# A change to a kernel

A Trainium2 kernel in raw Bass. Each change is traced through the code before it is run; then its result is given, and at the end why.

## The inputs

From the reference program:

~~~python
D_MODEL = 1024
BATCH = 1
SEQ = 256
DEPTH = 1
N_MEM = 256
EPS = 1e-6
FOX_HEADS = 8
FOX_HEAD_DIM = 64
FOX_WIDTH = FOX_HEADS * FOX_HEAD_DIM
Q_BLOCK = 128
GDN_HEADS = 4
GDN_HEAD_DIM = 128
GDN_WIDTH = GDN_HEADS * GDN_HEAD_DIM
CONV_WIDTH = 4
CHUNK = 64
MIX_WIDTH = FOX_WIDTH + GDN_WIDTH
IN_PROJ_SIZES = (FOX_WIDTH, FOX_WIDTH, FOX_WIDTH, FOX_HEADS,
                 GDN_WIDTH, GDN_WIDTH, GDN_WIDTH, GDN_WIDTH, GDN_HEADS, GDN_HEADS)
IN_PROJ_WIDTH = sum(IN_PROJ_SIZES)
SPLIT_POINTS = tuple(np.cumsum(IN_PROJ_SIZES)[:-1].tolist())
MEM_HEADS = 4
MEM_HEAD_DIM = D_MODEL // MEM_HEADS
D_FF = 2816
FFN_RESIDUAL_WEIGHT = 0.5
CONV_WIDTH_2 = D_MODEL
CONV_TAPS = 31
DIFF_HEADS = 8
DIFF_HEAD_DIM = 64
DIFF_V_DIM = 2 * DIFF_HEAD_DIM
QK_WIDTH = DIFF_HEADS * 2 * DIFF_HEAD_DIM
ATTN_WIDTH = DIFF_HEADS * DIFF_V_DIM
ROPE_THETA = 500000.0
ROPE_DIM = DIFF_HEAD_DIM // 4
IN_SIZES = (CONV_WIDTH_2, CONV_WIDTH_2, QK_WIDTH, QK_WIDTH, ATTN_WIDTH, D_MODEL, D_MODEL)
def setup_inputs(seed=0):
    out = dict(first_inputs(seed))
    for name, value in second_inputs(seed + 1).items():
        if name != "x":
            out[name + "_2"] = value
    return out
def setup_inputs(seed=0):
    import zlib
    import numpy as np
    out = dict(_drawn_inputs(seed))
    spreads = {}
    factors = {'ffn1_post_norm': 3.338,
     'gdn_out_norm': 3.304,
     'mix_post_norm': 2.901,
     'mem_pre_norm': 3.858,
     'mem_kv_norm': 2.733,
     'mem_post_norm': 3.343,
     'ffn2_pre_norm': 4.346,
     'ffn2_post_norm': 6.842,
     'norm1_g_2': 6.874,
     'conv_dw_b_2': 64.0,
     'conv_ln_g_2': 43.695,
     'conv_ln_b_2': 64.0,
     'b_pw2_2': 64.0,
     'q_norm_g_2': 8.0,
     'k_norm_g_2': 8.0,
     'lambda_q1_2': 64.0,
     'lambda_k1_2': 64.0,
     'lambda_q2_2': 8.0,
     'lambda_k2_2': 8.0,
     'subln_g_2': 39.775,
     'norm2_g_2': 6.784,
     'router_bias_2': 8.0}
    for name, (base, spread) in spreads.items():
        noise = np.random.default_rng([zlib.crc32(name.encode()), seed]).standard_normal(out[name].shape)
        drawn = base * np.exp(spread * noise) if base else spread * noise
        out[name] = __import__('jax').numpy.asarray(drawn.astype(out[name].dtype))
    for name, factor in factors.items():
        out[name] = (out[name] * factor).astype(out[name].dtype)
    return out
~~~

## The kernel

This version passes the check below. Parts that the changes do not touch are left out, as marked.

~~~python
from contextlib import ExitStack
import math
import numpy as np
import concourse.bass as bass
from concourse import mybir
F32 = mybir.dt.float32
F32R = mybir.dt.float32r
I32 = mybir.dt.int32
ALU = mybir.AluOpType
ACT = mybir.ActivationFunctionType
AX = mybir.AxisListType
P = 128
D = 1024
DC = D // P
S = 256
T = S // P
EPS = 1e-6
D_FF = 2816
FB = 256
NF = D_FF // FB
N_EXP = 64
NS = 4
SLOT = DC * 512 + 2 * D
LOADS = 3
PEEL = 2
STAGES = "ABCDEF"
NEG = -1e30
LEVELS = 6
ARENA = 16448
class Steps:
    def __init__(self, eng, own):
        self.eng, self.own, self.count = eng, own, {}
    def __call__(self, ins, sem=None):
        sem = self.own if sem is None else sem
        self.count[sem.name] = self.count.get(sem.name, 0) + 1
# ... lines 36 to 39 left out
        self.eng, self.full, self.free, self.n = eng, full, free, 0
    def fill(self):
        if self.n >= 8:
            self.eng.wait_ge(self.free, self.n - 7)
        self.n += 1
        return (self.n - 1) % 8
    def take(self):
        self.n += 1
        self.eng.wait_ge(self.full, self.n)
        return (self.n - 1) % 8
# ... lines 50 to 65 left out
def program(nc, A, out, ctx):
    sems = {}
    def sem(name):
        if name not in sems:
            sems[name] = ctx.enter_context(nc.semaphore(name))
        return sems[name]
    def sb(name, shape, dt=F32):
        return ctx.enter_context(nc.sbuf_tensor(name, shape, dt))
    ring = [sb(f"ring{i}", [P, SLOT]) for i in range(NS)]
    wide = [r[:, 0:DC * 512].rearrange("p (c n) -> p c n", c=DC) for r in ring]
    down = [r[:, DC * 512:SLOT].rearrange("p (f n) -> p f n", f=2) for r in ring]
    h = sb("h", [P, T, D])
    xn = sb("xn", [P, T, D])
    xT = sb("xT", [P, DC, S])
    ident = sb("ident", [P, P])
    tri1 = sb("tri1", [P, 2 * P])
    tri, ones = tri1[:, 0:P], tri1[:, P:2 * P]
# ... lines 83 to 87 left out
    earlier = sb("earlier", [P, 8, 8])
# ... lines 89 to 91 left out
    sm = sb("sm", [P, 528])
    gainb = [sb(f"gainb{i}", [P, D]) for i in range(2)]
    preg = sb("preg", [P, 5, DC])
    arena = sb("arena", [P, ARENA])
    ps = [ctx.enter_context(nc.psum_tensor(f"bank{i}", [P, 512], F32)) for i in range(8)]
    hybrid_gates = nc.dram_tensor("hybrid_gates", [2, P, T, D], F32).ap()
    def view(t, start, shape):
        v = t[:, start:start + int(np.prod(shape))]
        names = "abcd"[:len(shape)]
        if len(shape) > 1:
            v = v.rearrange(f"p ({' '.join(names)}) -> p {' '.join(names)}",
                            **{k: s for k, s in zip(names, shape)})
        return v
    def carve(start, *shape):
        end = start + int(np.prod(shape))
        assert end <= ARENA, (start, shape)
        return view(arena, start, shape), end
    def every(ap, *shape):
        for _ in shape:
            ap = ap.unsqueeze(1)
        return ap.to_broadcast([ap.shape[0], *shape, ap.shape[-1]])
    def along(ap, n):
        ap = ap.unsqueeze(len(ap.shape))
        return ap.to_broadcast([*ap.shape[:-1], n])
    psum_full, psum_free = sem("psum_full"), sem("psum_free")
    loaded = [sem(f"slot_loaded{i}") for i in range(NS)]
    v_step, a_step, g_step = sem("vector_step"), sem("scalar_step"), sem("gpsimd_step")
# ... lines 119 to 125 left out
    release = []
# ... lines 127 to 161 left out
        def pass_on(self, n):
            for _ in range(n):
                self.q.n += 1
                passed.append(((self.q.n - 1) % 8, self.q.n))
            self.do.count[psum_free.name] = self.do.count.get(psum_free.name, 0) + n
# ... lines 167 to 188 left out
        def take(self):
            b, full = passed[self.own]
            self.own += 1
            self.eng.wait_ge(psum_full, full)
            return b
# ... lines 194 to 224 left out
        part = {1.0: eps, 0.5: eps4}[weight]
# ... lines 226 to 332 left out
        for _ in range(2):
# ... lines 334 to 350 left out
        how = "(c p) n -> p c n" if natural else "(p c) n -> p c n"
        return weight(name).rearrange(how, c=DC)[:, :, lo:lo + n]
# ... lines 353 to 355 left out
        def load(self, parts):
            b = self.block
            self.block += 1
            if b >= NS:
                self.eng.wait_ge(*release[b - NS])
            pairs = parts(b % NS)
            assert len(pairs) == LOADS
            for dst, src in pairs:
                self.eng.dma_start(dst, src).then_inc(loaded[b % NS], 16)
# ... lines 365 to 393 left out
        return [sem(f"{tag}_{x}") for x in ("gu_full", "silu_set", "hidden_set", "down_done")]
# ... lines 395 to 420 left out
        gu_full, _, hidden_set, down_done = ff_sems(tag)
        _, low_set = ff_weight_sems(tag)
        assert pe.q.n % 8 == 4
        def second(a, j, first, last):
            b = a + NS * j
            pe.eng.wait_ge(hidden_set, 2 * b + 2)
            pe.eng.wait_ge(low_set[2], b + 1)
            for f in range(2):
                for t in range(T):
                    for i, (w, x) in enumerate(PAIRS):
                        for m in range(2):
                            ins = pe.eng.matmul(
                                ff_bank(t, m)[:], ff_h[x][:, a % 2, f, t * P:(t + 1) * P],
                                (last_down if last else ff_w[2])[w][:, f, m * 512:(m + 1) * 512],
                                start=first and f == 0 and i == 0,
                                stop=last and f == 1 and i == 2, skip_group_check=True)
            ins.then_inc(down_done, 1)
# ... lines 438 to 470 left out
        gu_full, silu_set, hidden_set, down_done = ff_sems(tag)
        high_set, _ = ff_weight_sems(tag)
# ... lines 473 to 494 left out
    def vec_ff(v, tag, n, base, gate_loaded=None):
        _, silu_set, hidden_set, down_done = ff_sems(tag)
# ... lines 497 to 534 left out
        base = []
# ... lines 536 to 584 left out
    STAGE_PARTS = {"A": dense("ffn1", 0, True), "D": dense("ffn2", 4, False)}
    FH, FD = 8, 64
    GH, GD, CH = 4, 128, 64
# ... lines 588 to 597 left out
    def mixer():
# ... lines 599 to 610 left out
        softT, _ = carve(0, 3 * FH, P)
# ... lines 612 to 652 left out
        def pe_part(pe):
# ... lines 654 to 771 left out
            for n in range(chunks):
# ... lines 773 to 797 left out
                ins.then_inc(psum_full, 1)
# ... lines 799 to 1052 left out
    def memory():
        MH, HC = 4, 2
# ... lines 1055 to 1072 left out
        def vec_squares(v):
            v.eng.wait_ge(loaded[mem_block[0] % NS], 16 * LOADS * (mem_block[0] // NS + 1))
# ... lines 1075 to 1101 left out
        def pe_part(pe):
# ... lines 1103 to 1113 left out
            for t in range(T):
                for hd in range(0, MH, 2):
# ... lines 1116 to 1121 left out
                    ins.then_inc(psum_full, 1)
            for t in range(T):
                pe.get()
                for hd in range(0, MH, 2):
# ... lines 1126 to 1131 left out
                    ins.then_inc(psum_full, 1)
            pe.get()
            for c in range(0, DC, 2):
# ... lines 1135 to 1140 left out
                ins.then_inc(psum_full, 1)
# ... lines 1142 to 1147 left out
            def take(dst, n):
                for c in range(0, DC, 2):
                    b = v.q.take()
                    do(e.tensor_copy(dst[:, c:c + 2, :], view(ps[b], 0, (2, S))), psum_free)
# ... lines 1152 to 1213 left out
    SHIFT1, SCALE1, GATE1, SHIFT2, SCALE2, GATE2 = range(6)
    parts_E = xT[:].rearrange("p (n k) s -> p n (k s)", n=4)
    group_heads = sb("group_heads", [P, 1])
    BIAS0 = ARENA - D
    bias_rows, _ = carve(BIAS0, D)
# ... lines 1219 to 1223 left out
    def pe_mod_parts(pe, which, halves=(0, 1)):
        for n in halves:
            w = wide[pe.slot()]
            b = pe.q.fill()
            for c in range(DC):
                k = c % GROUPS4
                rows = slice(32 * k, 32 * (k + 1))
                ins = pe.eng.matmul(ps[b][rows, :], cT[:, c:c + 1].to_broadcast([P, 32]),
                                    w[:, c, :], start=c < GROUPS4, stop=c >= DC - GROUPS4)
            ins.then_inc(psum_full, 1)
            pe.released()
    def pe_mod_sums(pe, which, parts, halves=(0, 1)):
        for n in halves:
# ... lines 1237 to 1240 left out
            pe.eng.matmul(ps[b][:], group_heads[:].to_broadcast([P, P]), parts[:, n, :],
                          start=False, stop=True).then_inc(psum_full, 1)
    def pe_mod(pe, which, parts, halves=(0, 1)):
        pe_mod_parts(pe, which, halves)
        pe_mod_sums(pe, which, parts, halves)
# ... lines 1246 to 1252 left out
    def vec_mod_parts(v, parts, halves=(0, 1)):
        for n in halves:
            b = v.q.take()
            v.do(v.eng.tensor_copy(parts[:, n, :], ps[b][:]), psum_free)
            v.feed()
# ... lines 1258 to 1265 left out
    def vec_ada_norm(v, scale, shift):
# ... lines 1267 to 1276 left out
        v.eng.sem_inc(gain_used, 1)
# ... lines 1278 to 1285 left out
    def vec_gated_product(v, bank, gate):
        for t in range(T):
            tiles = [bank(t, n) for n in range(2)]
            for n in range(2):
                at = slice(n * 512, (n + 1) * 512)
# ... lines 1291 to 1293 left out
    def hybrid():
        TAPS, MAPS, HD, HEADS = 31, 16, 64, 8
# ... lines 1296 to 1344 left out
        def pool_part(eng, g, gains_before):
# ... lines 1346 to 1350 left out
            eng.dma_start(bias_rows[6:7], A["b_pw2_2"]).then_inc(bias_loaded, 16)
# ... lines 1352 to 1354 left out
        def pe_part(pe):
            mm, tr = pe.eng.matmul, pe.eng.transpose
# ... lines 1357 to 1364 left out
            ins.then_inc(psum_full, 1)
# ... lines 1366 to 1373 left out
            for t in range(T):
                for c in range(0, DC, 4):
# ... lines 1376 to 1379 left out
                    ins.then_inc(psum_full, 1)
# ... lines 1381 to 1390 left out
            for t in range(T):
                kw = (t + 1) * P
                for maps in bank_heads(t, MAPS):
# ... lines 1394 to 1399 left out
                    ins.then_inc(psum_full, 1)
            for t in range(T):
                pe.get()
                blocks = [(hd, k) for hd in range(HEADS) for k in range(t + 1)]
                for i in range(0, len(blocks), 4):
# ... lines 1405 to 1408 left out
                    ins.then_inc(psum_full, 1)
                pe.get()
                for h0 in range(0, HEADS, 4):
# ... lines 1412 to 1417 left out
                    ins.then_inc(psum_full, 1)
# ... lines 1419 to 1423 left out
        def vec_part(v):
            e, do = v.eng, v.do
            tt, ts, cp, stt = e.tensor_tensor, e.tensor_scalar, e.tensor_copy, \
# ... lines 1427 to 1444 left out
            left = 2 * math.pi
            for bits in (2.0 ** -5, 2.0 ** -15, None):
                part = float(np.float32(left)) if bits is None else round(left / bits) * bits
# ... lines 1448 to 1450 left out
            top = float(np.nextafter(np.float32(math.pi), np.float32(0)))
# ... lines 1452 to 1485 left out
            for i in range(2):
                at = slice(i * T, (i + 1) * T)
# ... lines 1488 to 1589 left out
            e.sem_inc(arena_free, 1)
        def act_part(a):
# ... lines 1592 to 1601 left out
            for i in range(3):
                for n in range(2):
                    for t in range(T):
# ... lines 1605 to 1608 left out
                        f(dst, src, ACT.Copy).then_inc(psum_free, 1)
# ... lines 1610 to 1650 left out
        def sp_part(sp):
# ... lines 1652 to 1660 left out
        return (pe_part, vec_part, act_part, sp_part), pool_part
    if "E" in STAGES:
# ... lines 1663 to 1688 stand in the diff
            return parts_at(name, "arena", start, *shape), start + n
        e = 0
        tok_high, e = rounded("tokens_high", e, T, DC, P)
# ... lines 1692 to 1705 stand in the diff
        own, e = carve(e, 2, 2)
        sh_sg, e = carve(e, 2, S)
        sh_hid, e = carve(e, 2, S)
        router, e = carve(e, DC, N_EXP)
        gate2 = gainb[(len(gain_order)) % 2][:]
        scale2, e = carve(e, D)
        shift2, e = carve(e, D)
        gates, e = carve(e, T, N_EXP)
        scores, e = carve(e, T, N_EXP)
        choice, e = carve(e, T, N_EXP)
        left, e = carve(e, T, N_EXP)
        best, e = carve(e, T, GROUPS, 8)
        more, e = carve(e, T, GROUPS, GROUPS)
# ... lines 1719 to 1753 stand in the diff
        def pool_part(eng, g, load_bias):
            if not load_bias:
                eng.wait_ge(arena_free, 1)
            if load_bias:
# ... lines 1758 to 1760 left out
                eng.dma_start(bias_rows[6:7], A["b_pw2_2"]).then_inc(bias_loaded, 16)
# ... lines 1762 to 1765 left out
        def pe_part(pe):
            mm, tr, wait = pe.eng.matmul, pe.eng.transpose, pe.eng.wait_ge
# ... lines 1768 to 1773 left out
            for t in range(T):
                for c in range(DC):
                    ins = mm(ps[b][:, t * N_EXP:(t + 1) * N_EXP], xT[:, c, t * P:(t + 1) * P],
                             router[:, c, :], start=c == 0, stop=c == DC - 1)
# ... lines 1778 to 1794 stand in the diff
                        ins = mm(ps[2 * t + n][:], sh_hid[:, f, t * P:(t + 1) * P],
                                 down[s][:, f, n * 512:(n + 1) * 512], start=f == 0, stop=False,
                                 skip_group_check=True)
                return ins
            def pick(q, k):
                bank = ps[6 + k % 2]
                for n in range(2):
                    c = 2 * k + n
                    for t in range(T):
                        for x, part in enumerate((tok_high, tok_low)):
                            ins = mm(bank[:, n * 256:(n + 1) * 256], part[:, t, c, :],
                                     picks[q % 2][:, t].rearrange("p m s -> p (m s)"),
                                     start=t == 0 and x == 0, stop=t == T - 1 and x == 1)
# ... lines 1808 to 1819 stand in the diff
                wait(seated_set, i + 1)
                for t in range(T):
                    for n in range(2):
# ... lines 1823 to 1892 stand in the diff
                for j in range(2):
# ... lines 1894 to 1915 stand in the diff
            vec_ada_norm(v, scale2, shift2)
            vec_mod_parts(v, parts_F, (0,))
# ... lines 1918 to 1920 left out
            cp(gate2[:, 0:512], ps[b][:]).then_inc(psum_free, 1)
# ... lines 1922 to 1925 left out
            do(tt(tok_low[:], xn[:].rearrange("p t (q c) -> p t c q", c=DC),
                  tok_high[:].bitcast(F32), ALU.subtract), tokens_low_set)
            b = v.q.take()
# ... lines 1929 to 1934 stand in the diff
            do(ts(seat[:, 1, :, 0], seat[:, 0, :, 0], float(P), None, ALU.add))
            v.answer()
# ... lines 1937 to 1951 left out
            for t in range(T):
                by_group = choice[:, t].rearrange("p (g e) -> p g e", g=GROUPS)
                do(tt(by_group, by_group, along(rank[:, t], PER), ALU.add))
# ... lines 1955 to 2025 stand in the diff
                    do(tt(y_low[:, n, :], ps[6 + n][:], y_high[:, n, :].bitcast(F32),
                          ALU.subtract), y_low_set)
            wait(routed_done, 1)
            vec_gated_product(v, ff_bank, gate2)
        def act_part(a):
# ... lines 2031 to 2035 left out
               tokens_high_set)
# ... lines 2037 to 2042 stand in the diff
            def pack(n):
                q, k = n // 4, n % 4
                wait(pick_full, n + 1)
                do(f(packed[q % 2][:, 2 * k:2 * k + 2, :], view(ps[6 + k % 2], 0, (2, 256)),
# ... lines 2047 to 2057 stand in the diff
                    wait(y_full, 2 * i + n + 1)
                    do(f(y_high[:, n, :], ps[6 + n][:], ACT.Copy), y_high_set)
        def sp_part(sp):
# ... lines 2061 to 2063 left out
            wait = sp.eng.wait_ge
            gu = A["w_exp_gu_2"].rearrange("l e (p c) n -> (l e) p c n", c=DC)
            dn = A["w_exp_down_2"].rearrange("l e (f p) n -> (l e) p f n", p=P)
            sg_ = weight("w_sh_gu_2").rearrange("(p c) n -> p c n", c=DC)
# ... lines 2068 to 2113 stand in the diff
    def _(eng):
        pe = Pe(eng)
        eng.wait_ge(consts, 1)
        for i, (pe_part, _, _, _) in enumerate(stages):
# ... lines 2118 to 2122 left out
    def _(eng):
# ... lines 2124 to 2127 left out
        for i, (_, vec_part, _, _) in enumerate(stages):
# ... lines 2129 to 2133 left out
    def _(eng):
# ... lines 2135 to 2138 left out
        for i, (_, _, act_part, _) in enumerate(stages):
# ... lines 2140 to 2149 left out
    def _(eng):
        g = Steps(eng, g_step)
        def select(ap, pattern, base, mult, op, fill):
            g(eng.affine_select(out=ap, in_=ap, pattern=pattern, compare_op=op, fill=fill,
                                base=base, channel_multiplier=mult))
        half = slice(0, P // 2)
# ... lines 2156 to 2163 left out
        eng.sem_inc(consts, 1)
# ... lines 2165 to 2180 left out
        for k in range(LEVELS):
            w = 1 << k
            part = levels[:, k, :].rearrange("p (i c) -> p i c", c=2 * w)[:, :, w:2 * w]
# ... lines 2184 to 2191 stand in the diff
        for k, name in enumerate(gain_order):
            if k >= 2:
# ... lines 2194 to 2201 left out
    def _(eng):
        sp = Sp(eng)
        eng.dma_start(h[:], A["x"].rearrange("b (t p) d -> p (b t) d", p=P)).then_inc(x_loaded, 16)
        for _, _, _, sp_part in stages:
# ... lines 2206 to 2219 left out
~~~

## The check

Each version is built for the chip and then run in the instruction-level simulator with its race detector on. The run must end, and the outputs must be finite and agree with the reference within bounds. A version can fail by a data race, a semaphore race, a deadlock, NaN or inf, wrong values, a read of memory that it has not written, or a refusal by the build. The simulator fills memory that was never written with NaN and refuses most reads of bytes that still belong to an earlier tile.

## Change 1, to the kernel above

~~~diff
--- before.py
+++ after.py
@@ -1663,26 +1663,10 @@
         STAGE_PARTS["E"], pool_E = hybrid()
     def experts():
         GROUPS, PER, TOP_GROUPS, SCALE = 8, 8, 4, 2.5
-        SEATS, OVER, PAIRED = 64, 32, 2
-        COLS = N_EXP + OVER
-        NPAIR = COLS // 2
-        NQUAD = COLS // 4
-        AHEAD = 2
-        LATE = [(13 * x) % OVER for x in range(OVER)]
-        quads, one, two = [], 0, 0
-        for q in range(NQUAD):
-            late = 0 if q < AHEAD else \
-                (q - AHEAD + 1) * OVER // (NQUAD - AHEAD) - (q - AHEAD) * OVER // (NQUAD - AHEAD)
-            first = slice(0, 4, 2) if late == 2 else slice(0, 4 - late)
-            after = slice(1, 4, 2) if late == 2 else slice(4 - late, 4)
-            quads.append((one, 4 - late, first, N_EXP + two, late, after))
-            one, two = one + 4 - late, two + late
-        assert (one, two) == (N_EXP, OVER)
-        column = [0] * COLS
-        for q, (c0, n0, at0, c1, n1, at1) in enumerate(quads):
-            for c, n, at in ((c0, n0, at0), (c1, n1, at1)):
-                for k, m in enumerate(range(4)[at][:n]):
-                    column[4 * q + m] = c + k
+        SEATS, LANES, STEPS = 32, 4, 32
+        COLS = LANES * STEPS
+        NOCT = STEPS // 2
+        ROUND = 1.5 * 2 ** 23
         def rounded(name, start, *shape):
             n = int(np.prod(shape))
             assert start + n <= ARENA
@@ -1692,14 +1676,16 @@
         tok_low, e = rounded("tokens_low", e, T, DC, P)
         picks, seated, y_high = [None] * 2, [None] * 2, None
         for i in range(2):
-            picks[i], e = rounded(f"picks{i}", e, T, 4, SEATS)
+            picks[i], e = rounded(f"picks{i}", e, T, 2 * LANES, SEATS)
             seated[i], e = rounded(f"seated{i}", e, S)
+        tables0 = e
         y_high, e = rounded("y_high", e, 2, 512)
         y_low, e = rounded("y_low", e, 2, 512)
         sg, e = carve(e, 256)
         hid, e = carve(e, 256)
         hidT, e = carve(e, 2, P)
         turn, e = carve(e, T, COLS)
+        turn64, e = carve(e, T, N_EXP)
         seat, e = carve(e, T, COLS, 2)
         count1, e = carve(e, P)
         token1, e = carve(e, S)
@@ -1719,35 +1705,46 @@
         bias64, e = carve(e, N_EXP)
         parts_F, e = carve(e, 2, 512)
         assert e <= BIAS0
-        turnT = view(arena, BIAS0, (S,))
-        gatesT = view(arena, BIAS0 + S, (S,))
-        late_of = view(arena, BIAS0 + 2 * S, (OVER,))
-        before = view(arena, BIAS0 + 2 * S + OVER, (OVER,))
-        late_turn = view(arena, BIAS0 + 2 * S + 2 * OVER, (OVER,))
+        ties, x = carve(tables0, N_EXP)
+        order, x = carve(x, N_EXP)
+        number, x = carve(x, N_EXP + 2)
+        block, x = carve(x, 2, STEPS, LANES)
+        under, x = carve(x, 2, STEPS, LANES)
+        blocks, x = carve(x, 2, STEPS, LANES)
+        again, x = carve(x, STEPS, LANES)
+        offset, x = carve(x, STEPS, LANES)
+        turnT, x = carve(x, S)
+        gatesT, x = carve(x, S)
+        assert x <= tables0 + 2 * D
         gsum, rank, total = view(sm, 0, (T, GROUPS)), view(sm, 16, (T, GROUPS)), \
             view(sm, 32, (T,))
-        many, blocks, upto, since = (view(sm, 40 + 2 * i, (2,)) for i in range(4))
-        late_rows = view(sm, 48, (OVER,))
-        late_no = sb("late_block_numbers", [P, OVER])
-        live = sb("block_has_tokens", [1, COLS], I32)
-        late_expert = sb("late_block_expert", [1, OVER], I32)
+        upto, since, share, start = view(sm, 40, (4,)), view(sm, 44, (1,)), view(sm, 45, (1,)), \
+            view(sm, 46, (2,))
+        rows = view(sm, 64, (2 * COLS,))
+        expert_at = sb("block_expert", [1, COLS], I32)
+        fresh = sb("block_is_new", [1, COLS], I32)
         packed = [x[:].rearrange("p a b -> p (a b)").rearrange("p (c n) -> p c n", c=DC)
                   for x in (xn, xT)]
         router_loaded = sem("router_loaded")
         tokens_high_set, tokens_low_set = sem("tokens_high_set"), sem("tokens_low_set")
         shared_full, shared_silu = sem("shared_gu_full"), sem("shared_silu_set")
         shared_hid, shared_done = sem("shared_hidden_set"), sem("shared_down_done")
-        mask_set, rank_full = sem("expert_mask_set"), sem("expert_rank_full")
-        tables_set, tables_full = sem("late_tables_set"), sem("late_tables_full")
-        late_full, late_set, live_set = sem("late_full"), sem("late_set"), sem("live_set")
+        gate2_parts_set = sem("gate2_parts_set")
+        mask_set, counts_full, rank_full = sem("expert_mask_set"), sem("counts_full"), \
+            sem("expert_rank_full")
+        order_set, order_full = sem("expert_order_set"), sem("expert_order_full")
+        blocks_set, experts_full, experts_set = sem("blocks_set"), sem("block_experts_full"), \
+            sem("block_experts_set")
+        turns_set, gates_set, tables_full = sem("turns_set"), sem("gates_set"), sem("tables_full")
+        tables_set, seats_full = sem("tables_set"), sem("block_seats_full")
         picks_set, pick_full, packed_set = sem("picks_set"), sem("pick_full"), sem("packed_set")
         own_full, own_set, seated_set = sem("own_full"), sem("own_set"), sem("seated_set")
-        gu_full, silu_set, hid_set = sem("pair_gu_full"), sem("pair_silu_set"), sem("pair_hid_set")
-        hidT_full, hidT_set = sem("pair_hidT_full"), sem("pair_hidT_set")
-        y_full, y_high_set, y_low_set = sem("pair_y_full"), sem("y_high_set"), sem("y_low_set")
+        gu_half, gu_full = sem("step_gu_half"), sem("step_gu_full")
+        silu_set, hid_set = sem("step_silu_set"), sem("step_hid_set")
+        hidT_full, hidT_set = sem("step_hidT_full"), sem("step_hidT_set")
+        y_full, y_high_set, y_low_set = sem("step_y_full"), sem("y_high_set"), sem("y_low_set")
         routed_done = sem("routed_done")
-        gu_in = [sem(f"expert_gu_in{i}") for i in range(NS)]
-        down_in = [sem(f"expert_down_in{i}") for i in range(NS)]
+        first_in, second_in, down_in = (sem(f"expert_{x}_in") for x in ("first", "second", "down"))
         base = []
         def slot_of(k):
             return (base[0] + 1 + k) % NS
@@ -1778,17 +1775,23 @@
             mm(ps[b][:, 128:256], ones, tri, start=True, stop=True)
             ins = mm(ps[b][:, 256:258], tri, ones[:, 0:2], start=True, stop=True)
             ins.then_inc(psum_full, 1)
-            pe_mod(pe, GATE2, parts_F, (1,))
+            pe_mod_parts(pe, GATE2, (1,))
+            wait(gate2_parts_set, 1)
+            b = pe.q.fill()
+            mm(ps[b][:], ident[:, GATE2:GATE2 + 1].to_broadcast([P, P]), bias_rows[:, 512:D],
+               start=True, stop=False)
+            mm(ps[b][:], group_heads[:].to_broadcast([P, P]), parts_F[:, 1, :], start=False,
+               stop=True).then_inc(psum_full, 1)
             pe.q.emptied()
             base.append(pe.block)
             s = pe.slot()
-            for f in range(2):
-                for k in range(2):
-                    for c in range(DC):
-                        at = slice((2 * k + f) * P, (2 * k + f + 1) * P)
-                        ins = mm(ps[4 + f][:, k * S:(k + 1) * S], wide[s][:, c, at], xT[:, c, :],
-                                 start=c == 0, stop=c == DC - 1)
-                ins.then_inc(shared_full, 1)
+            def shared_gu(f, k):
+                for c in range(DC):
+                    at = slice((2 * k + f) * P, (2 * k + f + 1) * P)
+                    ins = mm(ps[4 + f][:, k * S:(k + 1) * S], wide[s][:, c, at], xT[:, c, :],
+                             start=c == 0, stop=c == DC - 1)
+                if k:
+                    ins.then_inc(shared_full, 1)
             def shared_down(t):
                 for f in range(2):
                     for n in range(2):
@@ -1808,12 +1811,10 @@
                 ins.then_inc(pick_full, 1)
             def owners(i):
                 for t in range(T):
-                    for g in range(2):
-                        r = slice(SEATS * g, SEATS * (g + 1))
-                        m = 2 * (i % 2) + g
-                        ins = mm(ps[4 + i % 2][r, 256:258],
-                                 picks[i // 2 % 2][:, t, m, :].bitcast(F32),
-                                 seat[:, t, column[2 * i + g], :], start=t == 0, stop=t == T - 1)
+                    for g in range(LANES):
+                        ins = mm(ps[4 + i % 2][SEATS * g:SEATS * (g + 1), 256:258],
+                                 picks[i // 2 % 2][:, t, LANES * (i % 2) + g, :].bitcast(F32),
+                                 seat[:, t, LANES * i + g, :], start=t == 0, stop=t == T - 1)
                 ins.then_inc(own_full, 1)
             def scatter(i):
                 wait(y_low_set, 2 * (i + 1))
@@ -1823,70 +1824,79 @@
                         for part in (y_high, y_low):
                             ins = mm(ps[2 * t + n][:], seated[i % 2][:, t * P:(t + 1) * P],
                                      part[:, n, :], start=False,
-                                     stop=i == NPAIR - 1 and part is y_low, skip_group_check=True)
+                                     stop=i == STEPS - 1 and part is y_low, skip_group_check=True)
                 return ins
+            few = slice(0, N_EXP)
+            shared_gu(0, 0)
             wait(mask_set, 1)
+            for t in range(T):
+                mm(ps[7][:, 128:192], ones, left[:, t], start=t == 0, stop=t == T - 1)
+            for t in range(T):
+                ins = mm(ps[7][few, 192:194], left[:, t], ones[:, 0:2], start=t == 0,
+                         stop=t == T - 1)
+            ins.then_inc(counts_full, 1)
             mm(ps[7][:, 0:64], tri, left[:, 0], start=True, stop=True)
             mm(ps[7][:, 64:128], tri, left[:, 1], start=True, stop=False)
-            mm(ps[7][:, 64:128], ones, left[:, 0], start=False, stop=True)
-            for t in range(T):
-                mm(ps[7][:, 128:192], ones, left[:, t], start=t == 0, stop=t == T - 1)
-            for t in range(T):
-                ins = mm(ps[7][0:N_EXP, 192:194], left[:, t], ones[:, 0:2], start=t == 0,
-                         stop=t == T - 1)
-            ins.then_inc(rank_full, 1)
+            mm(ps[7][:, 64:128], ones, left[:, 0], start=False, stop=True).then_inc(rank_full, 1)
+            wait(order_set, 1)
+            mm(ps[7][few, 200:202], order[few], number[few, N_EXP:N_EXP + 2], start=True, stop=True)
+            mm(ps[7][few, 202:204], ones[few, few], number[few, N_EXP:N_EXP + 2], start=True,
+               stop=True).then_inc(order_full, 1)
+            wait(turns_set, 1)
+            for t in range(T):
+                tr(ps[6][few, t * P:(t + 1) * P], turn64[:, t], ident[:])
+            wait(blocks_set, 1)
+            mm(ps[7][0:32, 256:512], seat[few, 0, 0, 0:1].to_broadcast([N_EXP, 32]),
+               blocks[few].rearrange("p a b c -> p (a b c)"), start=True, stop=True)\
+                .then_inc(experts_full, 1)
+            shared_gu(0, 1)
+            wait(gates_set, 1)
+            for t in range(T):
+                ins = tr(ps[6][few, S + t * P:S + (t + 1) * P], gates[:, t, :], ident[:])
+            ins.then_inc(tables_full, 1)
+            shared_gu(1, 0)
+            wait(tables_set, 1)
+            now, shift = (x.rearrange("p b c -> p (b c)") for x in (blocks[few, 0], offset[few]))
+            for t in range(T):
+                at = slice(t * P, (t + 1) * P)
+                mm(ps[6][:, at], turnT[few, at], now, start=True, stop=False)
+                mm(ps[6][:, at], ones[few], shift, start=False, stop=True)
+                ins = mm(ps[6][:, S + t * P:S + (t + 1) * P], gatesT[few, at], now, start=True,
+                         stop=True)
+            ins.then_inc(seats_full, 1)
+            shared_gu(1, 1)
             wait(shared_hid, 2)
             shared_down(0)
-            wait(tables_set, 1)
-            mm(ps[7][0:N_EXP, 200:202], tri[0:N_EXP, 0:N_EXP], blocks[0:N_EXP], start=True,
-               stop=True)
-            for t in range(T):
-                tr(ps[6][0:N_EXP, t * P:(t + 1) * P], turn[:, t, 0:N_EXP], ident[:])
-                ins = tr(ps[6][0:N_EXP, S + t * P:S + (t + 1) * P], gates[:, t, :], ident[:])
-            ins.then_inc(tables_full, 1)
             shared_down(1).then_inc(shared_done, 1)
             release.append((shared_done, 1))
-            pe.block += COLS
-            wait(tables_set, 2)
-            few = slice(0, N_EXP)
-            for t in range(T):
-                at = slice(256 + t * OVER, 256 + (t + 1) * OVER)
-                mm(ps[7][:, at], turnT[few, t * P:(t + 1) * P], late_of[few], start=True, stop=False)
-                mm(ps[7][:, at], ones[few], late_turn[few], start=False, stop=True)
-                at = slice(320 + t * OVER, 320 + (t + 1) * OVER)
-                mm(ps[7][:, at], gatesT[few, t * P:(t + 1) * P], late_of[few], start=True, stop=True)
-            mm(ps[7][0:32, 384:384 + OVER], seat[few, 0, 0, 0:1].to_broadcast([N_EXP, 32]), late_of[few],
-               start=True, stop=True).then_inc(late_full, 1)
             wait(tokens_high_set, 1)
             wait(tokens_low_set, 1)
             wait(picks_set, 1)
             owners(0)
             for k in range(4):
-                if k % 2:
-                    wait(late_set, 1)
                 if k >= 2:
                     wait(packed_set, k - 1)
                 pick(0, k)
-            for i in range(NPAIR):
+            lanes = [slot_of(g) for g in range(LANES)]
+            for i in range(STEPS):
                 q, half = i // 2, i % 2
-                slots = [slot_of(2 * i + g) for g in range(2)]
-                use = [(2 * i + g) // NS + 1 for g in range(2)]
-                for g in range(2):
-                    wait(gu_in[slots[g]], 32 * use[g])
+                more = q + 1 < NOCT
                 wait(packed_set, 4 * (q + 1))
                 wait(own_set, i + 1)
-                for c in range(DC):
-                    for g in range(2):
-                        at = half * P + g * SEATS
-                        ins = mm(ps[4 + half][SEATS * g:SEATS * (g + 1), :],
-                                 packed[q % 2][:, c, at:at + SEATS], wide[slots[g]][:, c, :],
-                                 start=c == 0, stop=c == DC - 1, skip_group_check=True)
-                ins.then_inc(gu_full, 1)
+                for part, arrived, read in ((0, first_in, gu_half), (4, second_in, gu_full)):
+                    wait(arrived, 16 * LANES * (i + 1))
+                    for c in range(part, part + 4):
+                        for g, s in enumerate(lanes):
+                            at = half * P + g * SEATS
+                            ins = mm(ps[4 + half][SEATS * g:SEATS * (g + 1), :],
+                                     packed[q % 2][:, c, at:at + SEATS], wide[s][:, c, :],
+                                     start=c == 0, stop=c == DC - 1, skip_group_check=True)
+                    ins.then_inc(read, 1)
                 if i:
                     scatter(i - 1)
-                if i + 1 < NPAIR:
+                if i + 1 < STEPS:
                     owners(i + 1)
-                if q + 1 < NQUAD:
+                if more:
                     wait(picks_set, q + 2)
                     pick(q + 1, 2 * half)
                 wait(hid_set, i + 1)
@@ -1894,22 +1904,21 @@
                     ins = tr(ps[4 + half][:, j * P:(j + 1) * P], hid[:, j * P:(j + 1) * P],
                              ident[:])
                 ins.then_inc(hidT_full, 1)
-                if q + 1 < NQUAD:
+                if more:
                     pick(q + 1, 2 * half + 1)
-                for g in range(2):
-                    wait(down_in[slots[g]], 16 * use[g])
+                wait(down_in, 16 * LANES * (i + 1))
                 wait(hidT_set, i + 1)
                 for n in range(2):
-                    if q + 1 < NQUAD:
+                    if more:
                         wait(packed_set, 4 * (q + 1) + 2 * half + n + 1)
                     for j in range(2):
-                        for g in range(2):
+                        for g, s in enumerate(lanes):
                             r = slice(SEATS * g, SEATS * (g + 1))
                             ins = mm(ps[6 + n][r, :], hidT[:, j, r],
-                                     down[slots[g]][:, j, n * 512:(n + 1) * 512],
+                                     down[s][:, j, n * 512:(n + 1) * 512],
                                      start=j == 0, stop=j == 1, skip_group_check=True)
                     ins.then_inc(y_full, 1)
-            scatter(NPAIR - 1).then_inc(routed_done, 1)
+            scatter(STEPS - 1).then_inc(routed_done, 1)
         def vec_part(v):
             e, do, wait = v.eng, v.do, v.eng.wait_ge
             tt, ts, cp = e.tensor_tensor, e.tensor_scalar, e.tensor_copy
@@ -1929,6 +1938,7 @@
             do(cp(left, view(ps[b], 0, (T, N_EXP))))
             do(cp(count1, ps[b][:, 128:256]))
             do(cp(seat[:, 0, :, 0], ps[b][:, 256:257].to_broadcast([P, COLS])), psum_free)
+            v.pass_on(2)
             v.ask()
             do(cp(token1[:, 0:P], count1))
             do(ts(token1[:, P:S], count1, float(P), None, ALU.add))
@@ -1955,71 +1965,81 @@
                 do(e.max(best[:, t, 0, :], choice[:, t]))
                 do(e.match_replace(left[:, t], best[:, t, 0, :], choice[:, t], 2 * NEG))
             do(tt(left, left, choice, ALU.not_equal), mask_set)
+            few = slice(0, N_EXP)
+            of = number[few, N_EXP:N_EXP + 1]
+            wait(counts_full, 1)
+            do(ts(number[few], ps[7][few, 128:194], 1.0 / SEATS, 0.5 - 0.5 / SEATS, ALU.mult,
+                  ALU.add))
+            do(ts(number[few], number[few], ROUND, None, ALU.add))
+            do(ts(number[few], number[few], -ROUND, None, ALU.add))
+            do(e.scalar_tensor_tensor(ties[few], number[few, 0:N_EXP], of, tri[few, few],
+                                      ALU.is_equal, ALU.mult))
+            do(e.scalar_tensor_tensor(order[few], number[few, 0:N_EXP], of, ties[few],
+                                      ALU.is_lt, ALU.add), order_set)
+            wait(rank_full, 1)
+            do(tt(turn64, view(ps[7], 0, (T, N_EXP)), left, ALU.mult), turns_set)
+            wait(order_full, 1)
+            do(cp(upto[few], ps[7][few, 200:204]))
+            do(ts(share[few], upto[few, 2:3], 1.0 / COLS, None, ALU.mult))
+            do(tt(since[few], upto[few, 0:1], of, ALU.subtract))
+            place = count1[few].rearrange("p (g s) -> p s g", g=LANES)
+            for x in range(2):
+                do(ts(start[few, x:x + 1], share[few], -1.0 - x, 0.5 / COLS - 0.5, ALU.mult,
+                      ALU.add))
+                do(ts(block[few, x], place, share[few], start[few, x:x + 1], ALU.mult, ALU.add))
+            do(ts(block[few], block[few], ROUND, None, ALU.add))
+            do(ts(block[few], block[few], -ROUND, None, ALU.add))
+            do(ts(under[few], block[few], upto[few, 0:1], None, ALU.is_lt))
+            do(e.scalar_tensor_tensor(blocks[few], block[few], since[few], under[few],
+                                      ALU.is_ge, ALU.mult), blocks_set)
             do(tt(gates, scores, left, ALU.mult))
             do(e.tensor_reduce(total, gates, AX.X, ALU.add))
             do(e.reciprocal(total, total))
             do(ts(total, total, SCALE, None, ALU.mult))
-            do(tt(gates, gates, along(total, N_EXP), ALU.mult))
-            do(cp(seat[:, :, 0:N_EXP, 1], gates))
-            vec_mod_parts(v, parts_F, (1,))
-            b = v.q.take()
-            do(cp(gate2[:, 512:D], ps[b][:]), psum_free)
-            for f in range(2):
-                wait(shared_silu, f + 1)
-                do(tt(sh_hid[:, f], sh_sg[:, f], ps[4 + f][:, S:2 * S], ALU.mult), shared_hid)
+            do(tt(gates, gates, along(total, N_EXP), ALU.mult), gates_set)
+            wait(experts_full, 1)
+            do(cp(rows[0:1], ps[7][0:1, 256:512]))
+            do(ts(expert_at[:], rows[0:1, 0:COLS], -1.0, 0.0, ALU.add, ALU.max))
+            do(tt(rows[0:1, 0:COLS], rows[0:1, 0:COLS], rows[0:1, COLS:2 * COLS], ALU.subtract))
+            do(ts(fresh[:], rows[0:1, 0:COLS], 0.0, None, ALU.not_equal), experts_set)
+            do(tt(again[few], block[few, 0], block[few, 1], ALU.is_equal))
+            do(ts(offset[few], block[few, 0], since[few], -float(SEATS), ALU.subtract, ALU.mult))
+            do(e.scalar_tensor_tensor(offset[few], again[few], -4.0 * S, offset[few],
+                                      ALU.mult, ALU.add))
+            do(tt(offset[few], offset[few], blocks[few, 0], ALU.mult))
+            wait(tables_full, 1)
+            do(cp(turnT[few], ps[6][few, 0:S]))
+            do(cp(gatesT[few], ps[6][few, S:2 * S]), tables_set)
             def choose(q):
-                c0, n0, at0, c1, n1, at1 = quads[q]
+                at = slice(2 * LANES * q, 2 * LANES * (q + 1))
                 for t in range(T):
-                    for c, n, at in ((c0, n0, at0), (c1, n1, at1)):
-                        if n:
-                            last = t == T - 1 and (c == c1 or not n1)
-                            do(tt(picks[q % 2][:, t, at, :], every(count1[:, 0:SEATS], n),
-                                  along(turn[:, t, c:c + n], SEATS), ALU.is_equal),
-                               picks_set if last else None)
+                    do(tt(picks[q % 2][:, t], every(count1[:, 0:SEATS], 2 * LANES),
+                          along(turn[:, t, at], SEATS), ALU.is_equal),
+                       picks_set if t == T - 1 else None)
             def seats(i):
                 wait(own_full, i + 1)
                 do(cp(own[:, i % 2], ps[4 + i % 2][:, 256:258]), own_set)
                 do(ts(seated[i % 2][:], token1, own[:, i % 2, 0:1], None, ALU.is_equal),
                    seated_set)
-            wait(rank_full, 1)
-            do(tt(turn[:, :, 0:N_EXP], view(ps[7], 0, (T, N_EXP)), left, ALU.mult))
-            do(ts(live[:, 0:N_EXP], ps[7][0:1, 128:192], 0.5, None, ALU.is_gt), live_set)
-            few = slice(0, N_EXP)
-            do(cp(many[few], ps[7][few, 192:194]))
-            do(ts(blocks[few], many[few], SEATS + 0.5, None, ALU.is_gt))
-            for k in (2, 3):
-                do(e.scalar_tensor_tensor(blocks[few], many[few], k * SEATS + 0.5, blocks[few],
-                                          ALU.is_gt, ALU.add), tables_set if k == 3 else None)
+            wait(seats_full, 1)
+            do(cp(turn, view(ps[6], 0, (T, COLS))))
+            do(cp(seat[:, :, :, 1], view(ps[6], S, (T, COLS))))
             choose(0)
-            wait(tables_full, 1)
-            do(cp(upto[few], ps[7][few, 200:202]))
-            do(tt(since[few], upto[few], blocks[few], ALU.subtract))
-            do(ts(late_of[few], late_no[few], upto[few, 0:1], None, ALU.is_lt))
-            do(ts(before[few], late_no[few], since[few, 0:1], None, ALU.is_lt))
-            do(tt(late_of[few], late_of[few], before[few], ALU.subtract))
-            do(ts(late_turn[few], late_no[few], since[few, 0:1], 1.0, ALU.subtract, ALU.add))
-            do(ts(late_turn[few], late_turn[few], -float(SEATS), None, ALU.mult))
-            do(tt(late_turn[few], late_turn[few], late_of[few], ALU.mult))
-            do(cp(turnT[few], ps[6][few, 0:S]))
-            do(cp(gatesT[few], ps[6][few, S:2 * S]), tables_set)
+            for f in range(2):
+                wait(shared_silu, f + 1)
+                do(tt(sh_hid[:, f], sh_sg[:, f], ps[4 + f][:, S:2 * S], ALU.mult), shared_hid)
             choose(1)
-            wait(late_full, 1)
-            do(cp(turn[:, :, N_EXP:COLS], view(ps[7], 256, (T, OVER))))
-            do(cp(seat[:, :, N_EXP:COLS, 1], view(ps[7], 320, (T, OVER))))
-            do(cp(late_rows[0:1], ps[7][0:1, 384:384 + OVER]))
-            do(ts(live[:, N_EXP:COLS], late_rows[0:1], 0.5, None, ALU.is_gt))
-            do(ts(late_expert[:], late_rows[0:1], -1.0, 0.0, ALU.add, ALU.max), late_set)
             seats(0)
-            for i in range(NPAIR):
+            for i in range(STEPS):
                 half = i % 2
                 wait(silu_set, i + 1)
                 do(e.scalar_tensor_tensor(hid, ps[4 + half][:, 256:512], own[:, half, 1:2], sg,
                                           ALU.mult, ALU.mult), hid_set)
                 wait(hidT_full, i + 1)
                 do(cp(hidT, view(ps[4 + half], 0, (2, P))), hidT_set)
-                if i + 1 < NPAIR:
+                if i + 1 < STEPS:
                     seats(i + 1)
-                if half and i // 2 + 2 < NQUAD:
+                if half and i // 2 + 2 < NOCT:
                     choose(i // 2 + 2)
                 for n in range(2):
                     wait(y_high_set, 2 * i + n + 1)
@@ -2037,6 +2057,9 @@
             a.get()
             do(f(scores, left, ACT.Sigmoid))
             a.put()
+            do(f(parts_F[:, 1, :], ps[a.take()][:], ACT.Copy), gate2_parts_set)
+            a.eng.sem_inc(psum_free, 1)
+            f(gate2[:, 512:D], ps[a.take()][:], ACT.Copy).then_inc(psum_free, 1)
             for k in range(2):
                 wait(shared_full, k + 1)
                 do(f(sh_sg[:, k], ps[4 + k][:, 0:S], ACT.Silu), shared_silu)
@@ -2047,11 +2070,11 @@
                      ACT.Copy), packed_set)
             for k in range(4):
                 pack(k)
-            for i in range(NPAIR):
+            for i in range(STEPS):
                 half = i % 2
                 wait(gu_full, i + 1)
                 do(f(sg, ps[4 + half][:, 0:256], ACT.Silu), silu_set)
-                if i // 2 + 1 < NQUAD:
+                if i // 2 + 1 < NOCT:
                     for k in range(2):
                         pack(4 * (i // 2 + 1) + 2 * half + k)
                 for n in range(2):
@@ -2068,46 +2091,40 @@
             sd = weight("w_sh_down_2").rearrange("(f p) n -> p f n", p=P)
             sp.load(lambda s: [(wide[s][:, 0:4, :], sg_[:, 0:4, :]),
                                (wide[s][:, 4:8, :], sg_[:, 4:8, :]), (down[s], sd)])
-            def expert(c):
-                if c < N_EXP:
-                    return c
-                x = c - N_EXP
-                return sp.eng.value_load(late_expert[0:1, x:x + 1], min_val=0, max_val=N_EXP - 1)
-            for i in range(NPAIR):
-                here = [(k, column[k], slot_of(k)) for k in (2 * i, 2 * i + 1)]
-                if i == AHEAD:
-                    wait(live_set, 1)
-                if i == 2 * AHEAD:
-                    wait(late_set, 1)
-                if i < AHEAD:
-                    for k, c, s in here:
-                        wait(*release[base[0] + 1 + k - NS])
-                        for a in (0, 4):
-                            sp.eng.dma_start(wide[s][:, a:a + 4, :], gu[c][:, a:a + 4, :])\
-                              .then_inc(gu_in[s], 16)
-                        sp.eng.dma_start(down[s], dn[c]).then_inc(down_in[s], 16)
-                    continue
-                which = [(expert(c), sp.eng.value_load(live[0:1, c:c + 1], min_val=0, max_val=1))
-                         for _, c, _ in here]
-                wait(gu_full, i - 1)
-                for (k, c, s), (x, some) in zip(here, which):
-                    for a in (0, 4):
-                        sp.eng.dma_start(wide[s][:, a:a + 4, :].unsqueeze(1),
-                                         gu[bass.ds(x, 1), :, a:a + 4, :].rearrange(
-                                             "e p c n -> p e c n"), cond=some)\
-                          .then_inc(gu_in[s], 16)
-                wait(y_full, 2 * (i - 1))
-                for (k, c, s), (x, some) in zip(here, which):
-                    sp.eng.dma_start(down[s].unsqueeze(1),
-                                     dn[bass.ds(x, 1)].rearrange("e p f n -> p e f n"),
-                                     cond=some).then_inc(down_in[s], 16)
-            sp.block += COLS
-        def late_numbers(eng, g):
-            for x, number in enumerate(LATE):
-                g(eng.memset(late_no[:, x:x + 1], float(number)))
-        return (pe_part, vec_part, act_part, sp_part), pool_part, late_numbers
+            def number_at(x, top):
+                return sp.eng.value_load(x, min_val=0, max_val=top)
+            def first(g, x, **how):
+                half(g, x, 0, first_in, **how)
+            def second(g, x, **how):
+                half(g, x, 4, second_in, **how)
+            def half(g, x, a, arrived, **how):
+                sp.eng.dma_start(wide[slot_of(g)][:, a:a + 4, :].unsqueeze(1),
+                                 gu[bass.ds(x, 1), :, a:a + 4, :].rearrange("e p c n -> p e c n"),
+                                 **how).then_inc(arrived, 16)
+            def last(g, x, **how):
+                sp.eng.dma_start(down[slot_of(g)].unsqueeze(1),
+                                 dn[bass.ds(x, 1)].rearrange("e p f n -> p e f n"),
+                                 **how).then_inc(down_in, 16)
+            wait(experts_set, 1)
+            here = [number_at(expert_at[0:1, g:g + 1], N_EXP - 1) for g in range(LANES)]
+            for g, x in enumerate(here):
+                wait(*release[base[0] + 1 + g - NS])
+                first(g, x)
+                second(g, x)
+            for g, x in enumerate(here):
+                last(g, x)
+            for i in range(1, STEPS):
+                here = [(number_at(expert_at[0:1, c:c + 1], N_EXP - 1),
+                         number_at(fresh[0:1, c:c + 1], 1))
+                        for c in range(LANES * i, LANES * (i + 1))]
+                for read, count, load in ((gu_half, i, first), (gu_full, i, second),
+                                          (y_full, 2 * i, last)):
+                    wait(read, count)
+                    for g, (x, new) in enumerate(here):
+                        load(g, x, cond=new)
+        return (pe_part, vec_part, act_part, sp_part), pool_part
     if "F" in STAGES:
-        STAGE_PARTS["F"], pool_F, late_numbers = experts()
+        STAGE_PARTS["F"], pool_F = experts()
     stages = [STAGE_PARTS[x] for x in STAGES]
     block = ctx.enter_context(nc.Block())
     @block.tensor
@@ -2184,8 +2201,6 @@
             g(eng.memset(part, 1.0))
             select(part, [[-2 * w, P // (2 * w)], [0, w]], 0, 1, ALU.is_ge, 0.0)
             select(part, [[2 * w, P // (2 * w)], [0, w]], w, -1, ALU.is_gt, 0.0)
-        if "F" in STAGES:
-            late_numbers(eng, g)
         eng.sem_inc(consts, 1)
         for dst, src in params[PRE_GAINS:]:
             eng.dma_start(dst, src, allow_slow_non_contiguous=True).then_inc(params_loaded, 16)
~~~

### Trace

1. The diff in order.
- Constants: 64 seats and 96 columns in pairs become SEATS=32, LANES=4, STEPS=32, COLS=128, NOCT=16.
- Arena: picks become (T,8,32); `turn64` is new; the tables are carved at `tables0`, over y_high and y_low.
- `sm` views, `expert_at`, `fresh` and new semaphores.
- PE: the second half of gate2 is inlined, `shared_gu` is split, counts, ranks and tables use banks 6 and 7, and the step loop uses four lanes.
- Vector: `pass_on(2)`, then counts, order, blocks and seats. Scalar: takes the two gate2 banks.
- SP: three shared DMA semaphores and conditional loads. `late_numbers` is removed.

2. Space. tok_high and tok_low take 4096 words; picks and seated 2*(512+256), giving 5632; y_high and y_low 7680; sg, hid, hidT 8448; turn 256, turn64 128, seat 512 give 9344; count1 and token1 9728; own 9732; sh_sg and sh_hid 10756; router 11268; scale2 and shift2 13316; four tables of 128 give 13828; best and more 14084; bias64 14148; parts_F 15172. BIAS0 is 15424, so the assert holds. The overlay is 64+64+66+3*256+2*128+2*256 = 1730, under 2048. `rows` ends at 320 of 528 in `sm`. The small new SBUF tensors add 384 bytes net over the removed ones, and the whole total cannot be formed from the printed lines.

3. Does the overlay destroy live tables? y_high is first written after `wait(y_full, 1)`. PE reads turnT, gatesT and offset before `seats_full`, and y_full follows on the same PE queue. Vector finishes its own reads before `tables_set`, for which PE waits. Closed.

4. Gate2 banks. PE fills the logits bank, then the parts bank, then the sums bank. Vector takes the first and passes two; Scalar takes two with `a.take()`. PE waits `gate2_parts_set` before the sum, and `pe.q.emptied()` follows. Counts agree: the vector feed and the sums helper leave together. The helper's opening lines are left out.

5. Arithmetic. A count of 1 gives 0.03125+0.484375 = 0.516, rounded to 1; 32 gives 1.484, so 1; 33 gives 1.516, so 2; 0 gives 0. This is a ceiling. `tri[k,n]` is 1 for k<=n, as count1 = n+1 shows. `order` therefore sums larger counts plus ties with lower index, an inclusive prefix. Blocks total at most 128.

6. Positions. Column 4*s+g holds position p = 32*g+s. `block[0]` rounds p*total/128 - 0.496, a floor, with largest fraction 0.992-0.496 < 0.5. At p=0 the previous block is -1, which matches no expert, so `fresh` is set. Repeats get an offset of -1024 and match no seat. Column turns are rank - 32*j, and unselected tokens are at or below 0. Values look right.

7. SP loads. At i=1, `gu_half >= 1` comes after PE waited `first_in` at 64, so the four earlier DMAs have landed. At i=16 the counts are 16 and 1024, and at i=31 they are 31 and 1984. The Trainium skill's DMA page warns about two in-flight DMAs sharing a semaphore; here each wait asks for the full sum of everything issued, and the next group starts only after it. Closed. Lane 3 reuses the shared slot and waits `shared_done` through `release`. Skipped conditional loads incrementing is what the earlier `cond=some` loads also relied on.

8. Deadlock? PE waits in the order mask, order, turns, blocks, gates, tables, shared_hid. Vector sets mask, order, turns, blocks, gates, experts, tables and then waits `seats_full`, which PE posts before `shared_gu(1, 1)`. The shared products follow. SP waits `experts_set`, after the shared load has been issued. No cycle.

9. Banks 4 to 7 in the main loop. Step 0 writes bank 4, owners(1) writes bank 5; step 17 writes bank 5, owners(18) bank 4; step 31 has neither owners nor pick. hid waits the silu of the same bank. Lane outputs start at partitions 0, 32, 64 and 96, so their groups lie in separate quadrants.

10. Bank 7 while the counts are read. PE runs the count matmuls, `ins.then_inc(counts_full, 1)`, and at once `mm(ps[7][:, 0:64], tri, left[:, 0], ...)` and two more into 64:128. No wait stands between. Vector does `wait(counts_full, 1)` and reads `ps[7][few, 128:194]`. Is the read ordered against those three writes? The first semaphore after them is `rank_full`, which vector waits for only after `order_set`. Nothing orders them. The columns differ, but the bank and quadrants 0 and 1 are the same. The Trainium skill's PSUM page says that a TensorE write and a VectorE read on one bank and quadrant collide even at disjoint columns, and must be guarded by bank, not by address.

11. A second place. After `order_set`, PE writes `ps[7][few, 200:204]`, while vector, past `rank_full`, reads `view(ps[7], 0, (T, N_EXP))` for `turn64`. PE does not wait for `turns_set` until after those matmuls. Again one bank, unordered.

12. Do the other reads share this? The upto copy from bank 7 finishes before `blocks_set`, for which PE waits before writing 256:512. The row copy is covered by `tables_set` and `picks_set`. Bank 6 tables are copied before `tables_set`, and seats before `picks_set`. The removed block had one `rank_full` after all its bank 7 writes, so step 10 is new with this change.

13. Weighing. The tables, slots and counts hold. The two unordered bank 7 pairs remain, the count read being met first and independent of data. A checker that compared bytes only would let them by, which leaves some chance of a pass. The forecast is a PSUM bank conflict in bank 7 between the rank matmuls and the count read.

Verdict before the run: it fails with a data race (chance of passing: 42 in 100).

### Result

The version failed with a data race.

~~~text
PsumBankConflict: PSUM bank conflict (core 0): DVE READ(bank7) and the earlier PE WRITE(bank7) both use PSUM bank 7, partitions 0-31, and nothing orders them: the earlier instruction is PE instruction #4308 and engine DVE is only synchronized with PE instructions through #4305.
Prior Instruction I-3998 :  PE Matmult out=[dt.float32@bank7_set+64:[[512, 128], [1, 64]]] in=[dt.float32@arena_set+13700:[[16448, 128], [1, 64]], dt.float32@tri1_set+128:[[256, 128], [1, 128]]] start_tensor_calc=False stop_tensor_calc=True tile_size=(128, 128) tile_position=(0, 0)  update:S[expert_rank_full]++1
Current Instruction I-9611 : DVE TensorScalarPtr wait:S[counts_full]>=1 out=[dt.float32@arena_set+5760:[[16448, 64], [1, 66]]] in=[dt.float32@bank7_set+128:[[512, 64], [1, 66]], 0.03125, 0.484375] op0=AluOpType.mult reverse0=False op1=AluOpType.add reverse1=False apply_transpose=False is_tensor_scalar_addr=False is_scalar_tensor_tensor=False is_tensor_tensor_scan=False negate_second_output=False  update:S[vector_step]++1
~~~

## Trying a fix

Step 10: the DVE read waiting `counts_full` is ordered only through PE #4305; #4308, the last rank matmul, updates `expert_rank_full` and writes bank 7. Step 11 is the same slip against `turn64`. Ranks need another bank: bank 6 is next rewritten after `turns_set`.

~~~diff
--- before.py
+++ after.py
@@ -1836,7 +1836,7 @@
                          stop=t == T - 1)
             ins.then_inc(counts_full, 1)
-            mm(ps[7][:, 0:64], tri, left[:, 0], start=True, stop=True)
-            mm(ps[7][:, 64:128], tri, left[:, 1], start=True, stop=False)
-            mm(ps[7][:, 64:128], ones, left[:, 0], start=False, stop=True).then_inc(rank_full, 1)
+            mm(ps[6][:, 0:64], tri, left[:, 0], start=True, stop=True)
+            mm(ps[6][:, 64:128], tri, left[:, 1], start=True, stop=False)
+            mm(ps[6][:, 64:128], ones, left[:, 0], start=False, stop=True).then_inc(rank_full, 1)
             wait(order_set, 1)
             mm(ps[7][few, 200:202], order[few], number[few, N_EXP:N_EXP + 2], start=True, stop=True)
@@ -1978,5 +1978,5 @@
                                       ALU.is_lt, ALU.add), order_set)
             wait(rank_full, 1)
-            do(tt(turn64, view(ps[7], 0, (T, N_EXP)), left, ALU.mult), turns_set)
+            do(tt(turn64, view(ps[6], 0, (T, N_EXP)), left, ALU.mult), turns_set)
             wait(order_full, 1)
             do(cp(upto[few], ps[7][few, 200:204]))
~~~

Ranks now use bank 6 and counts bank 7. The next bank 7 write waits for `order_set`, after the count read; the transposes into bank 6 wait for `turns_set`, after the rank read. Bank 6 should be empty after `pe.q.emptied()`. No count or space changes. The main risk is a later fault that the early stop hid, in the conditional loads, the lane matmuls or the block arithmetic. Chance of passing: 75 in 100.

The patched version passed the check.

The run confirms that the patched version passes; it was not run on a chip. It does not test the step 11 pair alone. The patch cures the fault: PE writes the ranks to bank 6 while vector reads the counts in bank 7, and it adds no wait. The printed lines show no overlap given up. That bank 6 is empty after `pe.q.emptied()` rests on left-out lines.

## Why change 1 failed

The deciding rule, in the message and in the Trainium skill's PSUM page, is to order by bank and quadrant, not by address. Before the change, the rank matmuls came first and the one `rank_full` followed the last count matmul, so vector's read was ordered after both.

A chip would be harmed too, whenever the accesses overlap: the page says the hardware does not arbitrate, raises `PSUM_COLLISION` and gives colliding reads mostly wrong data.

The trace in hindsight. The forecast was right, and step 10 decided it.

Step 12 is false in "one `rank_full` after all its bank 7 writes": the removed lines wrote bank 7 again at `200:202` after `wait(tables_set, 1)`, and from column 256 after `wait(tables_set, 2)`.

Recounted and right: 15172 under 15424, 1730 under 2048, net 384 bytes, waits of 64, 1024 and 1984. The message's offsets 5760 and 13700 agree with the layout.

Step 11's pair is real by the code, but no run reported it; the patched version lacks it, since `turn64` reads bank 6. Step 4 rested partly on left-out helper lines, step 7 on earlier `cond=some` loads; the patched version keeps both.

To carry over. When one semaphore over several matmul groups in a PSUM bank is split so that a reader can start early, check every later matmul that PE issues before a wait that shows that read done (the next wait need not be such a one, as `order_set` is not for the `turn64` read): if it writes the same bank and quadrant, even at other columns, the early read is unordered against it.
